# A change to a kernel

A Trainium2 kernel in Tile. Each change is traced through the code before it is run; then its result is given, and at the end why.

## The inputs

From the reference program:

~~~python
D_MODEL = 1024
BATCH = 1
SEQ = 512
DEPTH = 2
HEAD_DIM = 64
N_HEADS_MOBA = 4
N_HEADS_FOX = 4
N_HEADS_MLA = 4
N_HEADS_DIL = 4
W_MOBA = N_HEADS_MOBA * HEAD_DIM
W_FOX = N_HEADS_FOX * HEAD_DIM
W_DIL = N_HEADS_DIL * HEAD_DIM
MOBA_BLOCK = 256
MOBA_TOPK = 3
MOBA_Q_CHUNK = 64
Q_BLOCK = 128
MLA_Q_RANK = 192
MLA_KV_RANK = 128
MLA_NOPE_DIM = 64
MLA_ROPE_DIM = 32
MLA_V_DIM = 64
MLA_Q_UP = N_HEADS_MLA * (MLA_NOPE_DIM + MLA_ROPE_DIM)
MLA_KV_UP = N_HEADS_MLA * (MLA_NOPE_DIM + MLA_V_DIM)
W_MLA = N_HEADS_MLA * MLA_V_DIM
DILATED_CONFIGS = ((128, 1), (512, 4), (2048, 16))
ROPE_THETA = 10000.0
RMS_EPS = 1e-6
D_FF = -(-8 * D_MODEL // (3 * 256)) * 256
IN_SIZES = (3 * W_MOBA, 3 * W_FOX, N_HEADS_FOX, MLA_Q_RANK, MLA_KV_RANK, MLA_ROPE_DIM, 3 * W_DIL)
D_IN = 3 * W_MOBA + 3 * W_FOX + N_HEADS_FOX + MLA_Q_RANK + MLA_KV_RANK + MLA_ROPE_DIM + 3 * W_DIL
MIX_WIDTH = W_MOBA + W_FOX + W_MLA + W_DIL
kernel_name = "hybrid_parallel_heads_decoder"
def setup_inputs(seed: int = 0) -> dict:
    key = jax.random.key(seed)
    ks = jax.random.split(key, 16)
    f32 = jnp.float32
    def nrm(k, shape, fan_in):
        return jax.random.normal(k, shape, f32) * (fan_in ** -0.5)
    def gain(k, dim):
        return 1.0 + 0.02 * jax.random.normal(k, (DEPTH, dim), f32)
    x = jax.random.normal(ks[0], (BATCH, SEQ, D_MODEL), f32)
    positions = jnp.broadcast_to(jnp.arange(SEQ, dtype=jnp.int32)[None, :], (BATCH, SEQ))
    return {
        "x": x,
        "positions": positions,
        "w_in": nrm(ks[1], (DEPTH, D_MODEL, D_IN), D_MODEL),
        "b_forget": 0.1 * jax.random.normal(ks[2], (DEPTH, N_HEADS_FOX), f32),
        "g_mla_q": gain(ks[3], MLA_Q_RANK),
        "w_mla_q_up": nrm(ks[4], (DEPTH, MLA_Q_RANK, MLA_Q_UP), MLA_Q_RANK),
        "g_mla_kv": gain(ks[5], MLA_KV_RANK),
        "w_mla_kv_up": nrm(ks[6], (DEPTH, MLA_KV_RANK, MLA_KV_UP), MLA_KV_RANK),
        "w_out": nrm(ks[7], (DEPTH, MIX_WIDTH, D_MODEL), MIX_WIDTH),
        "g_pre_mix": gain(ks[8], D_MODEL),
        "g_post_mix": gain(ks[9], D_MODEL),
        "w_gate": nrm(ks[10], (DEPTH, D_MODEL, D_FF), D_MODEL),
        "w_up": nrm(ks[11], (DEPTH, D_MODEL, D_FF), D_MODEL),
        "w_down": nrm(ks[12], (DEPTH, D_FF, D_MODEL), D_FF),
        "g_pre_ffn": gain(ks[13], D_MODEL),
        "g_post_ffn": gain(ks[14], D_MODEL),
    }
def setup_inputs(seed=0):
    import zlib
    import numpy as np
    out = dict(_drawn_inputs(seed))
    spreads = {}
    factors = {'g_mla_q': 8.0, 'g_mla_kv': 7.451, 'g_post_ffn': 3.47, 'b_forget': 6.057}
    for name, (base, spread) in spreads.items():
        noise = np.random.default_rng([zlib.crc32(name.encode()), seed]).standard_normal(out[name].shape)
        drawn = base * np.exp(spread * noise) if base else spread * noise
        out[name] = __import__('jax').numpy.asarray(drawn.astype(out[name].dtype))
    for name, factor in factors.items():
        out[name] = (out[name] * factor).astype(out[name].dtype)
    return out
~~~

## The kernel

This version passes the check below.

~~~python
import math
from contextlib import ExitStack
import numpy as np
import concourse.bass as bass
import concourse.tile as tile
from concourse import mybir
from concourse._compat import with_exitstack
F32 = mybir.dt.float32
F32R = mybir.dt.float32r
I32 = mybir.dt.int32
AF = mybir.ActivationFunctionType
ALU = mybir.AluOpType
PSUM = bass.MemoryType.PSUM
P = 128
S = 512
NR = 16
NTMP = 7
WRAW = 4
WSPL = 6
PRW = 896
PTW = 256
PTB = 2
PT3 = 1
AHEAD = 0
PE_MANUAL = False
START = ["Activation", "DVE", "Pool"]
PSHARE_MIX = 5
PSHARE_FFN = 100
HEAD_SPANS = [(0, 2), (2, 4)]
NT = S // P
D = 1024
KD = D // P
FF = 2816
KF = FF // P
EPS = 1e-6
NEG = -1e30
C_MOBA, C_FOX, C_LAT, C_DIL = 0, 768, 1536, 1892
N_LAT = 356
L_CQ, L_CKV, L_KR = 4, 196, 324
K_ID, K_TRI, K_CAUSAL, K_DIL, K_SGN, K_FQ, K_FR = 0, 128, 256, 768, 1280, 1281, 1282
K_ALL = K_FR + 16
def _constants():
    c = np.zeros((P, K_ALL), np.float32)
    p = np.arange(P)
    c[:, K_ID:K_ID + P] = np.eye(P)
    c[:, K_TRI:K_TRI + P] = p[:, None] <= p[None, :]
    d = p[:, None] - np.arange(S)[None, :] + (S - P)
    c[:, K_CAUSAL:K_CAUSAL + S] = np.where(d >= 0, 0.0, NEG)
    m = (d <= 128).astype(int) + (d % 4 == 0) + (d % 16 == 0)
    c[:, K_DIL:K_DIL + S] = np.where((d >= 0) & (m > 0), np.log(np.maximum(m, 1)), NEG)
    c[:, K_SGN] = np.where(p % 64 < 32, -1.0, 1.0)
    c[:, K_FQ] = (10000.0 ** (-(p % 32) / 32.0)).astype(np.float32)
    c[:, K_FR:K_FR + 16] = (10000.0 ** (-np.arange(16) / 16.0)).astype(np.float32)
    return c
def _two_pi_parts():
    parts, rest = [], 2.0 * math.pi
    for _ in range(3):
        e = math.floor(math.log2(rest)) - 7
        v = math.floor(rest / 2.0 ** e) * 2.0 ** e
        parts.append(v)
        rest -= v
    parts.append(float(np.float32(rest)))
    return parts
def f32(ap):
    return ap.bitcast(F32)
@with_exitstack
def decoder(ctx, tc, x, positions, w_in, b_forget, g_mla_q, w_mla_q_up, g_mla_kv, w_mla_kv_up,
            w_out, g_pre_mix, g_post_mix, w_gate, w_up, w_down, g_pre_ffn, g_post_ffn, consts, out):
    nc = tc.nc
    depth = w_in.shape[0]
    keep = ctx.enter_context(tc.tile_pool(name="keep", bufs=1))
    wp = ctx.enter_context(tc.tile_pool(name="wp", bufs=1))
    small = ctx.enter_context(tc.tile_pool(name="small", bufs=8))
    ps_mm = ctx.enter_context(tc.tile_pool(name="ps_mm", bufs=3, space=PSUM))
    ps_s = ctx.enter_context(tc.tile_pool(name="ps_s", bufs=2, space=PSUM))
    ps_t = ctx.enter_context(tc.tile_pool(name="ps_t", bufs=2, space=PSUM))
    ps_o = ctx.enter_context(tc.tile_pool(name="ps_o", bufs=1, space=PSUM))
    def bank(pool, name):
        return pool.tile([P, 512], F32, name=name, tag=pool.name)
    scratch = ctx.enter_context(tc.tile_pool(name="scratch", bufs=1, space=bass.MemoryType.DRAM))
    x_mid = [scratch.tile([S, D], F32, name=f"x_mid{l}") for l in range(depth - 1)]
    def R(dt, name):
        return keep.tile([P, 512], dt, name=name, tag="ring", bufs=NR)
    def T(dt, name):
        return keep.tile([P, 512], dt, name=name, tag="temp", bufs=NTMP)
    def slot(tag, dt, name):
        n = 6 if tag == "E" else 4
        return keep.tile([P, n, 512], dt, name=name, tag="slot" + tag)[:, 0:4, :]
    def load_x(l, t):
        xt = [R(F32, "xt") for _ in range(2)]
        src = x[0] if l == 0 else x_mid[l - 1]
        for c in range(2):
            nc.sync.dma_start(xt[c], src[t * P:(t + 1) * P, 512 * c:512 * c + 512])
        return xt
    cst = keep.tile([P, K_ALL], F32, name="cst")
    x0 = load_x(0, 0)
    nc.scalar.dma_start(cst[:, K_ID:K_TRI], consts[:, K_ID:K_TRI])
    ident = cst[:, K_ID:K_ID + P]
    tri = cst[:, K_TRI:K_TRI + P]
    ones = keep.tile([P, P], F32, name="ones")
    nc.vector.memset(ones, 1.0)
    warm = small.tile([P, 1], F32, name="warm", tag="warm", bufs=1)
    nc.scalar.activation(warm, ones[:, 0:1], AF.Square)
    mhalf = keep.tile([P, 2], F32, name="mhalf")
    nc.vector.memset(mhalf, -0.5)
    cosT = keep.tile([P, S], F32, name="cosT")
    sinT = keep.tile([P, S], F32, name="sinT")
    cosN = keep.tile([P, NT, 16], F32, name="cosN")
    sinN = keep.tile([P, NT, 16], F32, name="sinN")
    pt3h = [keep.tile([P, 256], F32R, name=f"pt3h{i}") for i in range(PT3)]
    pt3l = [keep.tile([P, 256], F32R, name=f"pt3l{i}") for i in range(PT3)]
    for z in pt3h + pt3l:
        nc.vector.memset(f32(z[:, 0:P]), 0.0)
    def gain(src, l, queue=nc.scalar):
        g = [R(F32, "gain") for _ in range(2)]
        for c in range(2):
            queue.dma_start(g[c], src[l:l + 1, 512 * c:512 * c + 512].broadcast_to([P, 512]))
        return g
    chunk_no = [0]
    pool_share = [PSHARE_MIX]
    def weights(src, shape, parts=P, into=None):
        raw = wp.tile([P] + shape, F32, name="wraw", tag="wraw", bufs=WRAW)
        if into is None:
            hi = wp.tile([P] + shape, F32R, name="whi", tag="whi", bufs=WSPL)
            lo = wp.tile([P] + shape, F32R, name="wlo", tag="wlo", bufs=WSPL)
        else:
            hi, lo = into
        nc.sync.dma_start(raw[:parts], src)
        nc.scalar.copy(hi[:parts], raw[:parts])
        chunk_no[0] += 1
        if chunk_no[0] % pool_share[0] == 0:
            nc.gpsimd.tensor_tensor(lo[:parts], raw[:parts], f32(hi[:parts]), op=ALU.subtract)
        else:
            nc.vector.tensor_tensor(lo[:parts], raw[:parts], f32(hi[:parts]), op=ALU.subtract)
        return hi, lo
    def w_cols(l, c0, n, k0, kn):
        return w_in[l, k0 * P:(k0 + kn) * P, c0:c0 + n].rearrange("(k p) c -> p k c", p=P)
    def weights_v(l, c0, i):
        return weights(w_cols(l, c0, 256, 2 * i, 2), [2, 256])
    def mm3(ps, a_hi, a_lo, b_hi, b_lo, start, stop):
        nc.tensor.matmul(ps, a_hi, b_hi, start=start, stop=False)
        nc.tensor.matmul(ps, a_hi, b_lo, start=False, stop=False)
        nc.tensor.matmul(ps, a_lo, b_hi, start=False, stop=stop)
    def rstd(ss, n, w=1):
        r = small.tile([P, w], F32, name="rstd", tag="rstd")
        nc.vector.tensor_scalar(r, ss, 1.0 / n, EPS, op0=ALU.mult, op1=ALU.add)
        nc.gpsimd.tensor_tensor(r, r, mhalf[:, 0:w], op=ALU.pow)
        return r
    def pre_norm(t, xt, g, h):
        hn, r = norm_stats(xt)
        return norm_turn(t, norm_apply(xt, g, hn, r), h)
    def norm_stats(xt):
        ss = small.tile([P, 2], F32, name="ss", tag="ss")
        hn = [T(F32, "hn") for _ in range(2)]
        for j in range(2):
            nc.scalar.activation(hn[j], xt[j], AF.Square, accum_out=ss[:, j:j + 1])
        return hn, post_norm_prep(ss)
    def norm_apply(xt, g, hn, r):
        pts = []
        for j in range(2):
            nc.vector.scalar_tensor_tensor(hn[j], xt[j], r, g[j], op0=ALU.mult, op1=ALU.mult)
            pt = bank(ps_t, "hnT")
            for k in range(4):
                nc.tensor.transpose(pt[:, k * P:(k + 1) * P], hn[j][:, k * P:(k + 1) * P], ident)
            pts.append(pt)
        return pts
    def norm_turn(t, pts, h):
        for j in range(2):
            v = pts[j].rearrange("p (k t) -> p k t", k=4)
            hi, lo = [h[i][j][:, :, t * P:(t + 1) * P] for i in range(2)]
            last = nc.scalar.copy(hi, v), nc.vector.tensor_tensor(lo, v, f32(hi), op=ALU.subtract)
        return last
    def post_norm_prep(ss, r_of=D):
        tot = small.tile([P, 1], F32, name="sst", tag="sst")
        nc.vector.tensor_tensor(tot, ss[:, 0:1], ss[:, 1:2], op=ALU.add)
        return rstd(tot, r_of)
    def rope_tables():
        pos = T(F32, "pos")
        posn = small.tile([P, NT], F32, name="posn", tag="posn", bufs=1)
        posi = T(I32, "posi")
        posni = small.tile([P, NT], I32, name="posni", tag="posni", bufs=1)
        nc.scalar.dma_start(posi, positions[0:1, :].broadcast_to([P, S]))
        nc.scalar.dma_start(posni, positions.rearrange("o (t p) -> p (o t)", p=P))
        nc.vector.tensor_copy(pos, posi)
        nc.vector.tensor_copy(posn, posni)
        nc.vector.tensor_scalar(pos, pos, cst[:, K_FQ:K_FQ + 1], None, op0=ALU.mult)
        angn = small.tile([P, NT * 16], F32, name="angn", tag="angn", bufs=1)
        for t in range(NT):
            nc.vector.tensor_scalar(angn[:, 16 * t:16 * (t + 1)], cst[:, K_FR:K_FR + 16], posn[:, t:t + 1], None, op0=ALU.mult)
        kn = small.tile([P, NT * 16], F32, name="kn", tag="kn", bufs=1)
        magic = 1.5 * 2.0 ** 23
        pi = 3.1415925
        for ang, k, ct, st in ((angn, kn, cosN.rearrange("p t j -> p (t j)"), sinN.rearrange("p t j -> p (t j)")),
                               (pos, f32(posi), cosT, sinT)):
            nc.vector.tensor_scalar(k, ang, 1.0 / (2.0 * math.pi), magic, op0=ALU.mult, op1=ALU.add)
            nc.vector.tensor_scalar(k, k, magic, None, op0=ALU.subtract)
            for c in _two_pi_parts():
                nc.vector.scalar_tensor_tensor(ang, k, -c, ang, op0=ALU.mult, op1=ALU.add)
            nc.vector.tensor_scalar(ang, ang, pi, -pi, op0=ALU.min, op1=ALU.max)
            nc.vector.tensor_scalar(k, ang, -1.0, None, op0=ALU.mult)
            nc.vector.tensor_tensor(k, k, ang, op=ALU.max)
            nc.vector.tensor_scalar(k, k, -1.0, math.pi / 2.0, op0=ALU.mult, op1=ALU.add)
            nc.scalar.activation(ct, k, AF.Sin)
            nc.scalar.activation(st, ang, AF.Sin)
        nc.vector.tensor_scalar(sinT, sinT, cst[:, K_SGN:K_SGN + 1], None, op0=ALU.mult)
    def mixing(l, h_in, in_slots, out_slots, w_first):
        def hh(k, ts=slice(0, S)):
            return h_in[0][k // 4][:, k % 4, ts]
        def hl(k, ts=slice(0, S)):
            return h_in[1][k // 4][:, k % 4, ts]
        mix = {}
        def proj_v(c0, tag):
            w = []
            vt = new_v(tag)
            def fetch():
                w.extend(w_first if w_first and c0 == C_FOX + 512 else [weights_v(l, c0, i) for i in range(4)])
            def step(t):
                ps = bank(ps_mm, "ps_v")
                ts = slice(t * P, (t + 1) * P)
                for k in range(KD):
                    hi, lo = w[k // 2]
                    mm3(ps[:, 0:256], hh(k, ts), hl(k, ts), hi[:, k % 2, :], lo[:, k % 2, :], k == 0, k == KD - 1)
                    yield 0.33
                put_v(vt, t, ps[:, 0:256].rearrange("p (a b d) -> p a b d", a=2, b=2))
            return vt, [(None if t else fetch, lambda t=t: step(t), 2.6) for t in range(NT)]
        def new_v(tag):
            return slot(tag, F32R, "v").rearrange("p t (c d) -> p t c d", d=64)
        def put_v(vt, t, src):
            v = vt[:, t].rearrange("p (a c) d -> p a c d", a=2)
            hi, lo = v[:, :, 0:4:3, :], v[:, :, 1:3, :]
            nc.scalar.copy(hi, src)
            nc.vector.tensor_tensor(lo, src, f32(hi), op=ALU.subtract)
        def fetch_T(c0):
            return [weights(w_cols(l, c0, P, 4 * i, 4), [4, P]) for i in range(2)]
        def proj_T(w):
            ps = bank(ps_mm, "ps_qk")
            for i in range(2):
                hi, lo = w[i]
                for j in range(4):
                    k = 4 * i + j
                    mm3(ps, hi[:, j, :], lo[:, j, :], hh(k), hl(k), k == 0, k == KD - 1)
                    yield 0.65
            return ps
        def rope(ps, scale):
            a = T(F32, "rope_a")
            b = T(F32, "rope_b")
            nc.scalar.mul(a, ps, scale)
            for i in range(4):
                o = i ^ 1
                nc.scalar.dma_start(b[32 * o:32 * o + 32, :], a[32 * i:32 * i + 32, :])
            nc.vector.tensor_tensor(a, a, cosT, op=ALU.mult)
            nc.gpsimd.tensor_tensor(b, b, sinT, op=ALU.mult)
            nc.vector.tensor_tensor(a, a, b, op=ALU.add)
            return a
        def q_pair(src, scale):
            r = []
            for i in range(2):
                q = R(F32R, "q_stk")
                own, oth = slice(64 * i, 64 * i + 64), slice(64 - 64 * i, 128 - 64 * i)
                nc.scalar.mul(q[own], src[own], scale)
                nc.vector.scalar_tensor_tensor(q[oth], src[own], scale, f32(q[own]), op0=ALU.mult, op1=ALU.subtract)
                r.append(q)
            return r
        def k_pair(src):
            r = []
            kl = R(F32R, "kl_stk")
            for i in range(2):
                kh = R(F32R, "kh_stk")
                own, oth = slice(64 * i, 64 * i + 64), slice(64 - 64 * i, 128 - 64 * i)
                nc.scalar.copy(kh[own], src[own])
                nc.scalar.copy(kh[oth], src[own])
                nc.vector.tensor_tensor(kl[own], src[own], f32(kh[own]), op=ALU.subtract)
                r.append((kh, kl[own]))
            return r
        def proj_qk(c0, rotary):
            passes = {}
            q = {}
            w = {}
            def fetch(j):
                w[j] = fetch_T(c0 + P * (2 * (j % 2) + j // 2))
            def step_q(i):
                ps = yield from proj_T(w[2 * i])
                q[i] = q_pair(rope(ps, 0.125), 1.0) if rotary else q_pair(ps, 0.125)
            def step_k(i):
                ps = yield from proj_T(w[2 * i + 1])
                for j, (kh, kl) in enumerate(k_pair(rope(ps, 1.0) if rotary else ps)):
                    passes[2 * i + j] = [(q[i][j], kh), (q[i][j][64 * j:64 * j + 64], kl)]
            return passes, [(lambda j=j: fetch(j), lambda j=j: (step_k if j % 2 else step_q)(j // 2), 5.2) for j in range(4)]
        units_done = [0]
        half_mix = {}
        park = {}
        def attention(e0, tag, passes, vt, bias, spans, outer):
            units = [(h, sp) for sp in spans for h in range(4)] if outer else [(h, sp) for h in range(4) for sp in spans]
            return [(attend(e0, tag, h, sp[0], sp[1], passes, vt, bias), sum(sp) * (sp[1] - sp[0]) + sp[1], lambda h=h: h in passes)
                    for h, sp in units]
        def run(steps):
            for fetch, go, _ in steps:
                if fetch:
                    fetch()
                for _ in go():
                    pass
        def weave(parts):
            steps = [st for _, fill in parts for st in fill]
            pending = [st[0] for st in steps]
            def stream():
                for i, (_, go, _) in enumerate(steps):
                    upto = next((j for j in range(i + 1, len(steps)) if steps[j][0]), i) if AHEAD else i
                    for j in range(upto + 1):
                        if pending[j]:
                            pending[j]()
                            pending[j] = None
                    yield from go()
            work = stream()
            owed = [0.0]
            def spend(cost):
                owed[0] += cost
                while owed[0] > 0:
                    got = next(work, None)
                    if got is None:
                        owed[0] = 0.0
                        return
                    owed[0] -= got
            plan = []
            for units, fill in parts:
                rate = sum(f[2] for f in fill) / sum(u[1] for u in units)
                plan += [(gen, rate * weight, ready) for gen, weight, ready in units]
            def begin(i):
                while not plan[i][2]():
                    owed[0] -= next(work)
                next(plan[i][0])
            guard = tc.manual_schedule(engines={mybir.EngineType.PE}) if PE_MANUAL else ExitStack()
            with guard:
                begin(0)
                for i, (gen, cost, _) in enumerate(plan):
                    if i + 1 < len(plan):
                        begin(i + 1)
                    for _ in gen:
                        spend(cost / 3)
                spend(1e9)
        def attend(e0, tag, h, qa, qb, passes, vt, bias):
            neg = small.tile([P, NT], F32, name="neg", tag="neg", bufs=3)
            den = small.tile([P, NT], F32, name="den", tag="den", bufs=3)
            inv = small.tile([P, NT], F32, name="inv", tag="inv", bufs=3)
            pr = keep.tile([P, PRW], F32, name="pr", tag="pr", bufs=2)
            offs = {}
            off = 0
            for qt in range(qa, qb):
                nk = (qt + 1) * P
                ps = bank(ps_s, "ps_s")
                w = max(256, nk)
                n = len(passes[h])
                for i, (a, b) in enumerate(passes[h]):
                    nc.tensor.matmul(ps[:, 0:w], a[:, qt * P:(qt + 1) * P], b[:, 0:w], start=i == 0, stop=i == n - 1)
                p = pr[:, off:off + nk]
                nc.vector.tensor_tensor_reduce(p, ps[:, 0:nk], bias(h, qt, p), scale=-1.0, scalar=3e38,
                                               op0=ALU.add, op1=ALU.min, accum_out=neg[:, qt:qt + 1])
                nc.scalar.activation(p, p, AF.Exp, bias=neg[:, qt:qt + 1], scale=-1.0, accum_out=den[:, qt:qt + 1])
                nc.vector.reciprocal(inv[:, qt:qt + 1], den[:, qt:qt + 1])
                nc.vector.tensor_scalar(p, p, inv[:, qt:qt + 1], None, op0=ALU.mult)
                offs[qt] = off
                off += nk
            yield
            ncol = (qb - qa) * P
            po = bank(ps_o, "ps_o")
            ops = {}
            def turn(kt):
                q0 = max(kt, qa)
                n = (qb - q0) * P
                pt = bank(ps_t, "pT")
                for qt in range(q0, qb):
                    nc.tensor.transpose(pt[:, (qt - q0) * P:(qt - q0 + 1) * P], pr[:, offs[qt] + kt * P:offs[qt] + (kt + 1) * P], ident)
                if n > P:
                    th = keep.tile([P, PTW], F32R, name="pth", tag="pth", bufs=PTB)
                    tl = keep.tile([P, PTW], F32R, name="ptl", tag="ptl", bufs=PTB)
                    wh, wl = th[:, 0:n], tl[:, 0:n]
                    ops[kt] = (wh, wl, po[:, (q0 - qa) * P:ncol])
                else:
                    i = units_done[0] % PT3
                    units_done[0] += 1
                    wh, wl = pt3h[i][:, P:], pt3l[i][:, P:]
                    ops[kt] = (pt3h[i], pt3l[i], po[:, ncol - 256:ncol])
                nc.scalar.copy(wh, pt[:, 0:n])
                nc.vector.tensor_tensor(wl, pt[:, 0:n], f32(wh), op=ALU.subtract)
            def weigh(kt):
                mh, ml, o = ops[kt]
                v = vt[:, kt, 2 * h:2 * h + 2, :].rearrange("p a d -> p (a d)")
                nc.tensor.matmul(o, v, mh, start=kt == 0, stop=False)
                nc.tensor.matmul(o, v, ml, start=False, stop=kt == qb - 1)
            turn(0)
            turn(1)
            yield
            weigh(0)
            if qb > 2:
                turn(2)
            yield
            weigh(1)
            if qb > 2:
                turn(3)
            yield
            for kt in range(2, qb):
                weigh(kt)
            e = e0 + h // 2
            cols = slice(qa * P, qb * P)
            own, oth = slice(64 * (h % 2), 64 * (h % 2) + 64), slice(64 - 64 * (h % 2), 128 - 64 * (h % 2))
            if h % 2 == 0:
                half_mix[e, qa] = (T(F32, "mixf"), T(F32, "mixt"))
            mf, mt = half_mix[e, qa]
            nc.scalar.copy(mt[own, 0:ncol], po[oth, 0:ncol])
            nc.vector.tensor_tensor(mf[own, 0:ncol], po[own, 0:ncol], mt[own, 0:ncol], op=ALU.add)
            if h % 2 == 1:
                if e0 not in mix:
                    m = slot(tag, F32R, "mix")
                    for i in range(2):
                        mix[e0 + i] = (m[:, 2 * i, :], m[:, 2 * i + 1, :])
                mh, ml = mix[e]
                nc.scalar.copy(mh[:, cols], mf[:, 0:ncol])
                nc.gpsimd.tensor_tensor(ml[:, cols], mf[:, 0:ncol], f32(mh[:, cols]), op=ALU.subtract)
        def window(col):
            return lambda h, qt, tmp: cst[:, col + (NT - 1 - qt) * P:col + S]
        vt_fox, steps = proj_v(C_FOX + 512, out_slots[0])
        run(steps)
        lat = slot(out_slots[3], F32, "lat")
        lat = [lat[:, t, :] for t in range(NT)]
        acc = [bank(ps_mm, "ps_lat") for _ in range(3)] + [bank(ps_o, "ps_lat")]
        for k in range(KD):
            hi, lo = weights(w_in[l, k * P:(k + 1) * P, C_LAT:C_LAT + N_LAT], [N_LAT])
            for t in range(NT):
                ts = slice(t * P, (t + 1) * P)
                mm3(acc[t][:, 0:N_LAT], hh(k, ts), hl(k, ts), hi, lo, k == 0, k == KD - 1)
        for t in range(NT):
            nc.scalar.copy(lat[t][:, 0:N_LAT], acc[t][:, 0:N_LAT])
        if l == 0:
            with tc.issue_after(normed[0].ins):
                nc.scalar.dma_start(cst[:, K_TRI:], consts[:, K_TRI:])
        bf = small.tile([P, 4], F32, name="bf", tag="bf", bufs=1)
        nc.gpsimd.dma_start(bf, b_forget[l:l + 1, :].broadcast_to([P, 4]))
        fg = small.tile([P, NT, 4], F32, name="fg", tag="fg", bufs=1)
        ab = small.tile([P, NT, 4], F32, name="ab", tag="fab", bufs=1)
        ex = small.tile([P, NT, 4], F32, name="ex", tag="fex", bufs=1)
        up = small.tile([P, NT, 4], F32, name="up", tag="fup", bufs=1)
        for t in range(NT):
            nc.vector.tensor_tensor(fg[:, t, :], lat[t][:, 0:4], bf, op=ALU.add)
        nc.vector.tensor_scalar(ab, fg, -1.0, None, op0=ALU.mult)
        nc.vector.tensor_tensor(ab, ab, fg, op=ALU.min)
        nc.scalar.activation(ex, ab, AF.Exp)
        nc.vector.tensor_scalar(up, ex, 1.0, None, op0=ALU.add)
        nc.vector.tensor_scalar(ab, up, -1.0, None, op0=ALU.add)
        nc.vector.tensor_tensor(ex, ex, ab, op=ALU.subtract)
        nc.scalar.activation(ab, up, AF.Ln)
        nc.vector.reciprocal(up, up)
        nc.vector.tensor_tensor(ex, ex, up, op=ALU.mult)
        nc.vector.tensor_tensor(ab, ab, ex, op=ALU.add)
        nc.vector.tensor_scalar(fg, fg, 0.0, None, op0=ALU.min)
        nc.vector.tensor_tensor(fg, fg, ab, op=ALU.subtract)
        psc = bank(ps_s, "ps_cum")
        for t in range(NT):
            for u in range(t + 1):
                nc.tensor.matmul(psc[:, 4 * t:4 * t + 4], ones if u < t else tri, fg[:, u, :], start=u == 0, stop=u == t)
        cum = small.tile([P, NT, 4], F32, name="cum", tag="cum", bufs=1)
        ncum = small.tile([P, NT, 4], F32, name="ncum", tag="ncum", bufs=1)
        pv = psc[:, 0:16].rearrange("p (t h) -> p t h", h=4)
        nc.vector.tensor_copy(cum, pv)
        nc.vector.tensor_scalar(ncum, pv, -1.0, None, op0=ALU.mult)
        ncb = {}
        def fox_bias(h, qt, tmp):
            if h not in ncb:
                ps = bank(ps_s, "ps_ncb")
                for t in range(NT):
                    nc.tensor.matmul(ps[:, t * P:(t + 1) * P], ncum[:, t, h:h + 1].to_broadcast([P, P]), ident, start=True, stop=True)
                ncb[h] = T(F32, "ncb")
                nc.scalar.copy(ncb[h], ps)
            nk = (qt + 1) * P
            nc.vector.scalar_tensor_tensor(tmp, ncb[h][:, 0:nk], cum[:, qt, h:h + 1], window(K_CAUSAL)(h, qt, tmp),
                                           op0=ALU.add, op1=ALU.add)
            return tmp
        fox_passes, fox_qk = proj_qk(C_FOX, False)
        if l == 0:
            with tc.issue_after(normed[0].ins), tc.issue_after(normed[1].ins):
                rope_tables()
        gq = keep.tile([P, 192], F32, name="gq", tag="gq", bufs=1)
        gkv = keep.tile([P, P], F32, name="gkv", tag="gkv", bufs=1)
        nc.gpsimd.dma_start(gq, g_mla_q[l:l + 1, :].broadcast_to([P, 192]))
        nc.gpsimd.dma_start(gkv, g_mla_kv[l:l + 1, :].broadcast_to([P, P]))
        jk = T(F32, "jk")
        pq0, pq1 = bank(ps_t, "cq0T"), bank(ps_t, "cq1T")
        pkv = bank(ps_s, "ckvT")
        for t in range(NT):
            ss = small.tile([P, 2], F32, name="ss2", tag="ss2")
            zq, zkv = lat[t][:, L_CQ:L_CKV], lat[t][:, L_CKV:L_KR]
            nc.scalar.activation(jk[:, 0:192], zq, AF.Square, accum_out=ss[:, 0:1])
            nc.scalar.activation(jk[:, 192:320], zkv, AF.Square, accum_out=ss[:, 1:2])
            r = small.tile([P, 2], F32, name="r2", tag="r2")
            nc.vector.tensor_scalar(r[:, 0:1], ss[:, 0:1], 1.0 / 192, EPS, op0=ALU.mult, op1=ALU.add)
            nc.vector.tensor_scalar(r[:, 1:2], ss[:, 1:2], 1.0 / 128, EPS, op0=ALU.mult, op1=ALU.add)
            nc.gpsimd.tensor_tensor(r, r, mhalf, op=ALU.pow)
            nc.vector.scalar_tensor_tensor(zq, zq, r[:, 0:1], gq, op0=ALU.mult, op1=ALU.mult)
            nc.vector.scalar_tensor_tensor(zkv, zkv, r[:, 1:2], gkv, op0=ALU.mult, op1=ALU.mult)
            ts = slice(t * P, (t + 1) * P)
            nc.tensor.transpose(pq0[:, ts], lat[t][:, L_CQ:L_CQ + P], ident)
            nc.tensor.transpose(pq1[0:64, ts], lat[t][:, L_CQ + P:L_CKV], ident)
            nc.tensor.transpose(pkv[:, ts], zkv, ident)
        def split(src, rows=P):
            hi, lo = R(F32R, "sp_hi"), R(F32R, "sp_lo")
            nc.scalar.copy(hi[0:rows], src)
            nc.vector.tensor_tensor(lo[0:rows], src, f32(hi[0:rows]), op=ALU.subtract)
            return hi[0:rows], lo[0:rows]
        q0, q1, kvT = split(pq0), split(pq1[0:64], 64), split(pkv)
        run(fox_qk[:1])
        wq0 = weights(w_mla_q_up[l, 0:P, :], [384])
        wq1 = weights(w_mla_q_up[l, P:192, :], [384], 64)
        wkv = weights(w_mla_kv_up[l], [512])
        nat = keep.tile([P, 8, 4, 96], F32, name="nat", tag="slotE")
        qn = [nat[:, t] for t in range(NT)]
        kn = [nat[:, NT + t] for t in range(NT)]
        vt_mla = new_v(out_slots[1])
        def rope_nat(x1, x2, c, s, o1, o2, t1):
            nc.vector.tensor_tensor(o1, x1, c, op=ALU.mult)
            nc.vector.tensor_tensor(t1, x2, s, op=ALU.mult)
            nc.vector.tensor_tensor(o1, o1, t1, op=ALU.subtract)
            nc.vector.tensor_tensor(o2, x2, c, op=ALU.mult)
            nc.vector.tensor_tensor(t1, x1, s, op=ALU.mult)
            nc.vector.tensor_tensor(o2, o2, t1, op=ALU.add)
        for t in range(NT):
            ts = slice(t * P, (t + 1) * P)
            ps = bank(ps_mm, "ps_qup")
            mm3(ps[:, 0:384], q0[0][:, ts], q0[1][:, ts], wq0[0], wq0[1], True, False)
            mm3(ps[:, 0:384], q1[0][:, ts], q1[1][:, ts], wq1[0][0:64], wq1[1][0:64], False, True)
            qr = small.tile([P, 4, 32], F32, name="qr", tag="qr", bufs=2)
            t1 = small.tile([P, 4, 16], F32, name="t1", tag="t1", bufs=2)
            pv = ps[:, 0:384].rearrange("p (h d) -> p h d", h=4)
            nc.scalar.mul(qn[t][:, :, 0:64], pv[:, :, 0:64], 96.0 ** -0.5)
            nc.scalar.mul(qr, pv[:, :, 64:96], 96.0 ** -0.5)
            rope_nat(qr[:, :, 0:16], qr[:, :, 16:32], cosN[:, t, None, :].to_broadcast([P, 4, 16]),
                     sinN[:, t, None, :].to_broadcast([P, 4, 16]), qn[t][:, :, 64:80], qn[t][:, :, 80:96], t1)
            ps = bank(ps_mm, "ps_kvup")
            mm3(ps, kvT[0][:, ts], kvT[1][:, ts], wkv[0], wkv[1], True, True)
            kv = ps.rearrange("p (h c d) -> p h c d", h=4, c=2)
            nc.scalar.copy(kn[t][:, :, 0:64], kv[:, :, 0, :])
            put_v(vt_mla, t, ps.rearrange("p (a b c d) -> p a b c d", a=2, b=2, c=2)[:, :, :, 1, :])
            rk = small.tile([P, 32], F32, name="rk", tag="rk", bufs=2)
            rope_nat(lat[t][:, L_KR:L_KR + 16], lat[t][:, L_KR + 16:L_KR + 32], cosN[:, t, :], sinN[:, t, :],
                     rk[:, 0:16], rk[:, 16:32], t1[:, 0, :])
            nc.vector.tensor_copy(kn[t][:, :, 64:96], rk[:, None, :].to_broadcast([P, 4, 32]))
        run(fox_qk[1:2])
        mla_passes = {}
        def mla_head(h):
            qk = []
            for src in (qn, kn):
                pt = bank(ps_t, "natT")
                for t in range(NT):
                    nc.tensor.transpose(pt[0:96, t * P:(t + 1) * P], src[t][:, h, :], ident)
                qk.append(split(pt[0:96], 96))
            (qh, ql), (kh, kl) = qk
            mla_passes[h] = [(qh, kh), (ql, kh), (qh, kl)]
            yield 0.9
        heads = [(None, lambda h=h: mla_head(h), 0.9) for h in range(4)]
        vt_moba, v_moba = proj_v(C_MOBA + 512, out_slots[2])
        moba_passes, moba_qk = proj_qk(C_MOBA, True)
        dil_passes, dil_qk = proj_qk(C_DIL, True)
        run(heads[:1])
        vt_dil, v_dil = proj_v(C_DIL + 512, "E")
        causal = window(K_CAUSAL)
        early, late = [2, 3, 4, 5, 0, 1], [6, 7]
        wo = {}
        xt = []
        gains = []
        h2 = []
        park = {}
        def fetch_early(c):
            for e in early:
                wo[e, c] = weights(w_out[l, e * P:(e + 1) * P, 512 * c:512 * c + 512], [512])
        def fetch_late(c):
            q = slot(in_slots[1 + 2 * c], F32R, "wlate")
            for i, e in enumerate(late):
                wo[e, c] = weights(w_out[l, e * P:(e + 1) * P, 512 * c:512 * c + 512], [512],
                                   into=(q[:, 2 * i, :], q[:, 2 * i + 1, :]))
        def project(t, c, es):
            ts = slice(t * P, (t + 1) * P)
            ps = bank(ps_mm, "ps_out")
            for i, e in enumerate(es):
                mm3(ps, mix[e][0][:, ts], mix[e][1][:, ts], *wo[e, c], i == 0, i == len(es) - 1)
                yield 0.65
            return ps
        def parked(t, c):
            if c == 0:
                if not park:
                    park["q"] = slot(in_slots[2], F32, "park")
                park[t, c] = park["q"][:, t, :]
            else:
                park[t, c] = keep.tile([P, PRW], F32, name="park", tag="pr", bufs=2)[:, 0:512]
            return park[t, c]
        def step_first(t, c, es):
            ps = yield from project(t, c, es)
            nc.scalar.copy(parked(t, c), ps)
        def close(t, ys):
            ss = small.tile([P, 2], F32, name="ssp", tag="ssp")
            for c in range(2):
                jk = T(F32, "jk2")
                nc.scalar.activation(jk, ys[c], AF.Square, accum_out=ss[:, c:c + 1])
                nc.vector.tensor_tensor(park[t, c], ys[c], gains[0][c], op=ALU.mult)
            r = post_norm_prep(ss)
            for c in range(2):
                nc.vector.scalar_tensor_tensor(xt[t][c], park[t, c], r, xt[t][c], op0=ALU.mult, op1=ALU.add)
            pre_norm(t, xt[t], gains[1], h2)
        def prepare():
            gains.extend([gain(g_post_mix, l), gain(g_pre_ffn, l)])
            xt.extend(load_x(l, t) for t in range(NT))
            h2.extend(new_h(out_slots))
            fetch_early(1)
        def step_last(t):
            ps = yield from project(t, 1, early + late)
            parked(t, 1)
            close(t, [park[t, 0], ps])
        def step_close(t):
            for c in range(2):
                ps = yield from project(t, c, late)
                nc.vector.tensor_tensor(park[t, c], ps, park[t, c], op=ALU.add)
            close(t, [park[t, 0], park[t, 1]])
        def fetch_first():
            fetch_early(0)
            fetch_late(0)
            fetch_late(1)
        fox = attention(2, "M0", fox_passes, vt_fox, fox_bias, HEAD_SPANS, False)
        mla = attention(4, "M1", mla_passes, vt_mla, causal, HEAD_SPANS, False)
        moba = attention(0, "M2", moba_passes, vt_moba, causal, HEAD_SPANS, False)
        dil = attention(6, in_slots[0], dil_passes, vt_dil, window(K_DIL), [(0, 2), (2, 4)], True)
        weave([(fox, fox_qk[2:] + v_moba + heads[1:]),
               (mla, v_dil + moba_qk[:2]),
               (moba, moba_qk[2:] + dil_qk),
               (dil[0:4], [(fetch_first, lambda: step_first(2, 0, early), 3.9), (None, lambda: step_first(3, 0, early), 3.9)]),
               (dil[4:8], [(None, lambda: step_first(0, 0, early + late), 5.2), (None, lambda: step_first(1, 0, early + late), 5.2),
                           (prepare, lambda: step_last(0), 5.2), (None, lambda: step_last(1), 5.2)])])
        run([(None, lambda t=t: step_first(t, 1, early), 0) for t in (2, 3)])
        run([(None, lambda t=t: step_close(t), 0) for t in (2, 3)])
        return xt, h2
    def ffn(l, xt, h, f_slots, after):
        fq = []
        for tag in f_slots + ["M0", "M1"]:
            q = slot(tag, F32, "f")
            fq += [q[:, i, :] for i in range(4)]
        def w_of(src, j):
            cs = slice(j * P, (j + 1) * P)
            return [weights(src[l, 4 * i * P:4 * (i + 1) * P, cs].rearrange("(k p) c -> p k c", p=P), [4, P]) for i in range(2)]
        def block(ps, w, hs):
            for k in range(KD):
                hi, lo = w[k // 4]
                mm3(ps[:, hs], hi[:, k % 4, :], lo[:, k % 4, :], h[0][k // 4][:, k % 4, hs], h[1][k // 4][:, k % 4, hs],
                    k == 0, k == KD - 1)
        for j in range(KF):
            if j == 0:
                wg, wu, wg1 = w_of(w_gate, 0), w_of(w_up, 0), w_of(w_gate, 1)
                pg, pu, pg1 = bank(ps_mm, "ps_g"), bank(ps_mm, "ps_u"), bank(ps_mm, "ps_g")
                for hs in (slice(0, 256), slice(256, 512)):
                    for ps, w in ((pg, wg), (pu, wu), (pg1, wg1)):
                        block(ps, w, hs)
            else:
                if j == 1:
                    pg = pg1
                else:
                    wg, pg = w_of(w_gate, j), bank(ps_mm, "ps_g")
                    block(pg, wg, slice(0, 512))
                wu, pu = w_of(w_up, j), bank(ps_mm, "ps_u")
                block(pu, wu, slice(0, 512))
            f = fq[j]
            nc.scalar.activation(f, pg, AF.Silu)
            nc.vector.tensor_tensor(f, f, pu, op=ALU.mult)
        tail = 3
        gpost = gain(g_post_ffn, l)
        acc = [[bank(p, "ps_d") for p in ps] for ps in ((ps_t, ps_t), (ps_s, ps_s), (ps_mm, ps_mm), (ps_mm, ps_o))]
        def load(j):
            fh, fl = T(F32R, "fh"), T(F32R, "fl")
            nc.scalar.copy(fh, fq[j])
            nc.vector.tensor_tensor(fl, fq[j], f32(fh), op=ALU.subtract)
            return fh, fl, [weights(w_down[l, j * P:(j + 1) * P, 512 * c:512 * c + 512], [512]) for c in range(2)]
        def step(t, j, fh, fl, w, cs=(0, 1)):
            ts = slice(t * P, (t + 1) * P)
            for c in cs:
                mm3(acc[t][c], fh[:, ts], fl[:, ts], w[c][0], w[c][1], j == 0, j == KF - 1)
        for j in range(KF - tail):
            ops = load(j)
            for t in range(NT):
                step(t, j, *ops)
        ops = [load(j) for j in range(KF - tail, KF)]
        for t in range(NT):
            for c in range(2):
                for i in range(tail):
                    step(t, KF - tail + i, *ops[i], cs=(c,))
            y = [R(F32, "y") for _ in range(2)]
            ss = small.tile([P, 2], F32, name="ssp", tag="ssp")
            for c in range(2):
                jk = T(F32, "jk3")
                nc.scalar.activation(jk, acc[t][c], AF.Square, accum_out=ss[:, c:c + 1])
                nc.vector.tensor_tensor(y[c], acc[t][c], gpost[c], op=ALU.mult)
            r = post_norm_prep(ss)
            for c in range(2):
                nc.vector.scalar_tensor_tensor(xt[t][c], y[c], r, xt[t][c], op0=ALU.mult, op1=ALU.add)
            after(t)
    def new_h(slots):
        tiles = [slot(s, F32R, "h") for s in slots]
        return (tiles[0:2], tiles[2:4])
    set_a, set_b = ["0", "1", "2", "3"], ["4", "5", "6", "7"]
    g = gain(g_pre_mix, 0, nc.sync)
    h = new_h(set_a)
    xt = {0: x0}
    w_first = []
    with tc.manual_schedule(engines={getattr(mybir.EngineType, e) for e in START}):
        st, tr = {0: norm_stats(x0)}, {}
        for t in range(NT):
            w_first.append(weights_v(0, C_FOX + 512, t))
            if t + 1 < NT:
                xt[t + 1] = load_x(0, t + 1)
                st[t + 1] = norm_stats(xt[t + 1])
            normed = norm_turn(t, norm_apply(xt[t], g, *st[t]), h)
    for l in range(depth):
        pool_share[0] = PSHARE_MIX
        xt, h = mixing(l, h, set_a, set_b, w_first if l == 0 else None)
        nxt = []
        def after(t):
            dst = out[0] if l + 1 == depth else x_mid[l]
            for c in range(2):
                nc.sync.dma_start(dst[t * P:(t + 1) * P, 512 * c:512 * c + 512], xt[t][c])
            if l + 1 < depth:
                if not nxt:
                    nxt.append(gain(g_pre_mix, l + 1))
                    nxt.append(new_h(set_b))
                pre_norm(t, xt[t], nxt[0], nxt[1])
        pool_share[0] = PSHARE_FFN
        ffn(l, xt, h, set_a, after)
        if nxt:
            h = nxt[1]
        set_a, set_b = set_b, set_a
_INS = ["x", "positions", "w_in", "b_forget", "g_mla_q", "w_mla_q_up", "g_mla_kv", "w_mla_kv_up", "w_out",
        "g_pre_mix", "g_post_mix", "w_gate", "w_up", "w_down", "g_pre_ffn", "g_post_ffn"]
def kernel(**inputs):
    import concourse.bacc as bacc
    from concourse.bass_utils import run_bass_kernel_spmd
    nc = bacc.Bacc("TRN2", target_bir_lowering=False, num_devices=1)
    arrays, args = {}, []
    named = [(n, np.ascontiguousarray(inputs[n])) for n in _INS] + [("consts", _constants())]
    for name, a in named:
        arrays[f"in_{name}_dram"] = a
        args.append(nc.dram_tensor(f"in_{name}_dram", a.shape, mybir.dt.from_np(a.dtype), kind="ExternalInput").ap())
    o = nc.dram_tensor("out_0_dram", (1, S, D), F32, kind="ExternalOutput").ap()
    with tile.TileContext(nc) as tc:
        decoder(tc, *args, o)
    r = run_bass_kernel_spmd(nc, [arrays], core_ids=[0])
    return r.results[0]["out_0_dram"]
~~~

## The check

Each version is built for the chip and then run in the instruction-level simulator with its race detector on. The run must end, and the outputs must be finite and agree with the reference within bounds. A version can fail by a data race, a semaphore race, a deadlock, NaN or inf, wrong values, a read of memory that it has not written, or a refusal by the build. The simulator fills memory that was never written with NaN and refuses most reads of bytes that still belong to an earlier tile. Tile gives a tile its slot at its first write; tiles of one tag take their slots in the order in which the code first writes them, while other ready work may be reordered; a deadlock over slots is found when the kernel is built.

## Change 1, to the kernel above

~~~diff
--- before.py
+++ after.py
@@ -23,6 +23,7 @@
 PT3 = 1
 AHEAD = 0
 PE_MANUAL = False
+STARTORDER = "s0 a0 w0 t0 w1 w2 w3 s1 a1 s2 t1 a2 s3 t2 a3 t3"
 START = ["Activation", "DVE", "Pool"]
 PSHARE_MIX = 5
 PSHARE_FFN = 100
@@ -418,17 +419,26 @@
         def window(col):
             return lambda h, qt, tmp: cst[:, col + (NT - 1 - qt) * P:col + S]
         vt_fox, steps = proj_v(C_FOX + 512, out_slots[0])
-        run(steps)
         lat = slot(out_slots[3], F32, "lat")
         lat = [lat[:, t, :] for t in range(NT)]
-        acc = [bank(ps_mm, "ps_lat") for _ in range(3)] + [bank(ps_o, "ps_lat")]
+        steps[0][0]()
+        lat_hi = keep.tile([P, KD, N_LAT], F32R, name="lat_hi", tag="slotE")
+        lat_lo = slot(out_slots[1], F32R, "lat_lo").rearrange("p a b -> p (a b)")
+        wl = []
         for k in range(KD):
-            hi, lo = weights(w_in[l, k * P:(k + 1) * P, C_LAT:C_LAT + N_LAT], [N_LAT])
-            for t in range(NT):
-                ts = slice(t * P, (t + 1) * P)
-                mm3(acc[t][:, 0:N_LAT], hh(k, ts), hl(k, ts), hi, lo, k == 0, k == KD - 1)
+            if (k + 1) * N_LAT <= 4 * 512:
+                lo = lat_lo[:, k * N_LAT:(k + 1) * N_LAT]
+            else:
+                lo = wp.tile([P, N_LAT], F32R, name="wlo", tag="wlo", bufs=WSPL)
+            wl.append(weights(w_in[l, k * P:(k + 1) * P, C_LAT:C_LAT + N_LAT], [N_LAT], into=(lat_hi[:, k, :], lo)))
         for t in range(NT):
-            nc.scalar.copy(lat[t][:, 0:N_LAT], acc[t][:, 0:N_LAT])
+            for _ in steps[t][1]():
+                pass
+            ps = bank(ps_mm, "ps_lat")
+            ts = slice(t * P, (t + 1) * P)
+            for k in range(KD):
+                mm3(ps[:, 0:N_LAT], hh(k, ts), hl(k, ts), *wl[k], k == 0, k == KD - 1)
+            nc.scalar.copy(lat[t][:, 0:N_LAT], ps[:, 0:N_LAT])
         if l == 0:
             with tc.issue_after(normed[0].ins):
                 nc.scalar.dma_start(cst[:, K_TRI:], consts[:, K_TRI:])
@@ -704,13 +714,19 @@
     xt = {0: x0}
     w_first = []
     with tc.manual_schedule(engines={getattr(mybir.EngineType, e) for e in START}):
-        st, tr = {0: norm_stats(x0)}, {}
-        for t in range(NT):
-            w_first.append(weights_v(0, C_FOX + 512, t))
-            if t + 1 < NT:
-                xt[t + 1] = load_x(0, t + 1)
-                st[t + 1] = norm_stats(xt[t + 1])
-            normed = norm_turn(t, norm_apply(xt[t], g, *st[t]), h)
+        st, tr = {}, {}
+        for o in STARTORDER.split():
+            t = int(o[1])
+            if o[0] == "s":
+                if t:
+                    xt[t] = load_x(0, t)
+                st[t] = norm_stats(xt[t])
+            elif o[0] == "a":
+                tr[t] = norm_apply(xt[t], g, *st[t])
+            elif o[0] == "w":
+                w_first.append(weights_v(0, C_FOX + 512, t))
+            else:
+                normed = norm_turn(t, tr[t], h)
     for l in range(depth):
         pool_share[0] = PSHARE_MIX
         xt, h = mixing(l, h, set_a, set_b, w_first if l == 0 else None)
~~~

### Trace

**Step 1. The diff, hunk by hunk.**
- Hunk 1 adds the string `STARTORDER`. It touches no memory.
- Hunk 2 removes the upfront `run(steps)` and the four accumulators `acc` (three in `ps_mm`, one in `ps_o`).
- Hunk 2 adds `lat_hi` (tag `slotE`), `lat_lo` (tag `slot` + `out_slots[1]`), and extra tiles of tag `wlo` in `wp`. It splits all eight latent weight chunks first, then alternates `ps_v` and `ps_lat` in `ps_mm` for each t.
- Hunk 3 replaces the start loop by an interpreter of `STARTORDER`. It touches `xt`, `hn`, `hnT` (`ps_t`), `wraw`, `whi` and `wlo`.

**Step 2. Do the new tiles fit their slots?** `lat_hi` is 8 × 356 = 2848 fp32, or 11392 bytes per partition. Tag `slotE` already holds `nat` with 8·4·96 = 3072 fp32, or 12288 bytes, so the slot does not grow. `lat_lo` is a four-bank slot of 2048 fp32. The added `wlo` tile is 1424 bytes, and the tag already has 512-wide tiles of 2048 bytes. No space is added.

**Step 3. Which k go where?** The test is `if (k + 1) * N_LAT <= 4 * 512:`.
- k = 0 gives 356, which is inside.
- k = 4 gives 1780, which is inside; its slice is 1424 to 1780.
- k = 5 gives 2136, which exceeds 2048.

So k = 0..4 use `lat_lo`, and k = 5, 6, 7 each take a tile of tag `wlo`. Nothing runs out of bounds. Each `hi` and `lo` is written by `weights(..., into=...)` before the matmuls name it.

**Step 4. Start order, storage.** The string is s0 a0 w0 t0 w1 w2 w3 s1 a1 s2 t1 a2 s3 t2 a3 t3. Is each dictionary entry set before it is read? Every a follows its s and every t follows its a; `xt[0]` comes from `x0`. Yes.

The `temp` tag has 7 slots. At s2, tiles `hn1` and `hn2` are live, four in all; at s3, `hn2` and `hn3` are live, four again. `ps_t` has two banks: a0 fills both and t0 empties them; a1 fills both, t1 empties them before a2; t2 precedes a3. On the manually ordered DVE, t1's subtract comes before a2's multiply, so no bank is awaited by work placed in front of its release. The `ring` tag needs eight x tiles and two gains, against 16.

`wraw` has four buffers, and w0..w3 take exactly four. `whi` and `wlo` each take four of six. `normed` ends as t3's pair, so `normed[0].ins` and `normed[1].ins` exist. This hunk closes.

**Step 5. How many `wlo` tiles are live in the latent phase?** For l = 0, `fetch` does `w.extend(w_first ...)`. These four pairs were made with `into` None, so four `wlo` slots are theirs. Every `step(t)` reads `hi, lo = w[k // 2]` for all k, so `w[0]`'s lo is read last in `step(3)` at k = 1. Until then none of the four is released.

The latent loop then adds k = 5 (fifth slot), k = 6 (sixth) and k = 7 (seventh). `WSPL = 6`. So the first write of k = 7's lo, the subtract in `weights`, must await the release of `w[0]`'s lo, and that needs `step(3)` to have issued its k = 0 and k = 1 matmuls.

**Step 6. Can `step(3)` run without k = 7's lo?** It reads only h and `w`, so its data does not depend on it. Its output bank is the question: `ps = bank(ps_mm, "ps_v")`, and `ps_mm` has `bufs=3`. The code writes this tag in the order v0, lat0, v1, lat1, v2, lat2, v3, lat3, and tiles of one tag are first written in that order.

Trace it with k = 7's lo blocked, granting any reordering of other ready work:
- v0 takes bank A, completes, and `put_v` frees it.
- lat0 takes bank B. Its matmuls k = 0..6 can run; at k = 7 it needs `wl[7]`'s lo in `nc.tensor.matmul(ps, a_hi, b_lo, ...)`. It stays open, holding B, because `nc.scalar.copy(lat[t]...)` cannot read it yet.
- v1 takes bank C, completes and frees it.
- lat1 takes a free bank and stays open on the same operand.
- v2 takes the third bank, completes and frees it.
- lat2 is next in the tag and takes that bank, and also stays open.
- v3 now needs a bank, and all three belong to lat0, lat1 and lat2.

The cycle is then: lat0 waits for k = 7's lo; that lo waits for `w[0]`'s lo to be released; the release waits for v3; v3 waits for a `ps_mm` bank; each bank waits for a latent group to end.

**Step 7. Is there an escape?** Could another buffer serve? The old fourth accumulator went to `ps_o`; the new one uses only `ps_mm`. Could v3 overtake lat2? Only by a first write out of the tag's order, which Tile does not do. If PE kept strict program order, it would stop already at lat0's k = 7, with v3 behind it, so that schedule also locks. Could `w[0]` be released early? All four steps use it, and `mm3` reads `b_lo` in its second matmul. Could k = 7's lo get a different slot? Slots of the tag are six, held by w0..w3, k = 5 and k = 6; the latter two are read by lat3 and so live even longer.

For l = 1 the same count arises, since `weights_v` makes four `wlo` tiles there too.

**Step 8. Remaining places.** `lat_lo` shares its tag with `vt_mla`, and `lat_hi` shares `slotE` with `nat` and `vt_dil`. All those come later in code, and their first writes can await the last latent matmul, so they add no cycle of their own. The removed `acc` in `ps_o` takes no wait with it that Tile does not regenerate. In the bank of `ps_lat`, one group with `start` at k = 0 is open at a time, so no accumulation is disturbed; the Trainium skill's PSUM page states that such a start clears a whole bank's bits in the quadrants written, and only one group lives there.

**Step 9. Weighing.** The start order and the new storage close. The seventh `wlo` tile against six slots, together with three `ps_mm` banks and a `ps_v`/`ps_lat` alternation, makes a wait cycle on every schedule. It is met in layer 0, when slots are assigned at build. The forecast is a deadlock found when the kernel is built.

Verdict before the run: it deadlocks (chance of passing: 4 in 100).

### Result

The version deadlocked.

~~~text
DeadlockException: Deadlock detected!
Tile bf_6913 (needed by I-6914, InstDMACopy from kernel.py::446) is waiting for a slot of tag 'bf' (without tag= or offset=, a tile's tag is its name) of pool 'small' (bufs=1); all of that tag's slots are held by bf_502.
Tile gq_6950 (needed by I-6952, InstDMACopy from kernel.py::492) is waiting for a slot of tag 'gq' (without tag= or offset=, a tile's tag is its name) of pool 'keep' (bufs=1); all of that tag's slots are held by gq_579.
Tile gkv_6951 (needed by I-6953, InstDMACopy from kernel.py::493) is waiting for a slot of tag 'gkv' (without tag= or offset=, a tile's tag is its name) of pool 'keep' (bufs=1); all of that tag's slots are held by gkv_580.
Tile wlo_284 (needed by I-288, InstTensorTensor from kernel.py::135) is waiting for a slot of tag 'wlo' (without tag= or offset=, a tile's tag is its name) of pool 'wp' (bufs=6); all of that tag's slots are held by wlo_133, wlo_143, wlo_149, wlo_155, wlo_274, wlo_279.
Tile wraw_696 (needed by I-699, InstDMACopy from kernel.py::129) is waiting for a slot of tag 'wraw' (without tag= or offset=, a tile's tag is its name) of pool 'wp' (bufs=4); all of that tag's slots are held by wraw_285, wraw_647, wraw_653, wraw_690.
Tile whi_691 (needed by I-694, InstTensorCopy from kernel.py::130) is waiting for a slot of tag 'whi' (without tag= or offset=, a tile's tag is its name) of pool 'wp' (bufs=6); all of that tag's slots are held by whi_132, whi_142, whi_148, whi_154, whi_648, whi_654.
Tile ps_v_448 (needed by I-449, InstMatmult from kernel.py::142) is waiting for a slot of tag 'ps_mm' of pool 'ps_mm' (bufs=3); all of that tag's slots are held by ps_lat_316, ps_lat_369, ps_lat_422.
If the tiles on a line above must be live at the same time, raise bufs= for their tag or give some of them another tag.
  line 760, in kernel: with tile.TileContext(nc) as tc:
~~~

## Trying a fix

Steps 5 to 7 found it: wlo_284 is the seventh lo (k = 7) against bufs=6, held by the four start chunks wlo_133 to wlo_155 and by wlo_274, wlo_279. ps_v_448 is v3, waiting on ps_lat_316, ps_lat_369, ps_lat_422. The latent lo parts need storage outside tag wlo.

~~~diff
--- before.py
+++ after.py
@@ -424,11 +424,8 @@
         steps[0][0]()
         lat_hi = keep.tile([P, KD, N_LAT], F32R, name="lat_hi", tag="slotE")
-        lat_lo = slot(out_slots[1], F32R, "lat_lo").rearrange("p a b -> p (a b)")
+        lat_lo = [slot(out_slots[1 + i], F32R, "lat_lo").rearrange("p a b -> p (a b)") for i in range(2)]
         wl = []
         for k in range(KD):
-            if (k + 1) * N_LAT <= 4 * 512:
-                lo = lat_lo[:, k * N_LAT:(k + 1) * N_LAT]
-            else:
-                lo = wp.tile([P, N_LAT], F32R, name="wlo", tag="wlo", bufs=WSPL)
+            lo = lat_lo[k // 4][:, (k % 4) * N_LAT:(k % 4 + 1) * N_LAT]
             wl.append(weights(w_in[l, k * P:(k + 1) * P, C_LAT:C_LAT + N_LAT], [N_LAT], into=(lat_hi[:, k, :], lo)))
         for t in range(NT):
~~~

Each four-bank slot takes four chunks, 1424 of 2048 columns, so no latent chunk uses tag wlo and only the four value chunks remain there. The second slot, out_slots[2], is idle until vt_moba, whose first write comes later in code; no space is added. In layer 1 both slots wait only for reads of fq in the earlier FFN. The remaining risk is a later fault, in the start order or the slotE handover, that the build stopped short of. Chance of passing: 88 in 100.

The patched version passed the check.

The run confirms that, with all eight latent lo parts in two slots, both layers build and the outputs agree; the patched version was not run on a chip. The patch cures the fault and keeps the change. It gives up an early slot: `vt_moba` now waits for the last latent read. "only the four value chunks remain there" is too narrow: later chunks, such as those of `fetch_T`, can take the two spare `wlo` slots. No run tested `STARTORDER` alone.

## Why change 1 failed

The deciding rule is that a tile waits while all `bufs` slots of its tag are held, and a slot is freed only after the tile's last use, here its last reader. The message applies it to both tags of the cycle. Before the change `run(steps)` issued every reader of the V chunks before the latent loop, and that loop used each chunk in all four accumulators at once, so no `ps_v` bank waited for a latent group.

On a chip. The build stops while the instructions are being ordered, so no program exists and nothing reaches a chip.

The trace in hindsight. Steps 5 and 6 decided it, and the message bears them out. Step 4's count of four live `hn` tiles at s2 is an upper bound: a1, whose transposes are the last use of `hn1`, stands before s2 in the string, and four stays within `NTMP = 7`. Step 7's answers on early release and overtaking are borne out by the message, and the patched version passed once the lo parts had left the tag.

To carry over. When a change prefetches chunks into a tag that other live chunks already use, count the tiles held until the last reader against `bufs`, and check whether that reader needs a PSUM bank held by groups waiting for the missing chunk.
